# A change to a kernel

A Trainium2 kernel in Tile. Each change is traced through the code before it is run; then its result is given, and at the end why.

## The inputs

From the reference program:

~~~python
D_MODEL = 1024
BATCH = 1
SEQ = 512
DEPTH = 1
HG_WIDTH = D_MODEL // 2
HG_HEAD_DIM = 128
HG_HEADS = HG_WIDTH // HG_HEAD_DIM
ML_WIDTH = D_MODEL - HG_WIDTH
ML_V_DIM = 128
ML_HEADS = ML_WIDTH // ML_V_DIM
ML_QK_DIM = ML_V_DIM // 2
D_MIX = HG_WIDTH + ML_WIDTH
CONV_WIDTH = 4
D_FF = 2816
CHUNK = 64
EPS = 1e-6
SPLIT_SIZES = (HG_WIDTH, HG_WIDTH, HG_WIDTH, HG_WIDTH,
               ML_HEADS * ML_QK_DIM, ML_HEADS * ML_QK_DIM,
               ML_WIDTH, ML_WIDTH,
               ML_HEADS, ML_HEADS)
D_IN = 4 * HG_WIDTH + 2 * ML_HEADS * ML_QK_DIM + 2 * ML_WIDTH + 2 * ML_HEADS
kernel_name = "hymba_hgrn2_mlstm_macaron_sandwich"
_drawn_inputs = setup_inputs
def setup_inputs(seed: int = 0) -> dict:
    key = jax.random.key(seed)
    ks = jax.random.split(key, 16)
    nrm = jax.random.normal
    gate_bias = jnp.concatenate([
        0.1 * nrm(ks[8], (DEPTH, ML_HEADS)),
        jnp.linspace(3.0, 6.0, ML_HEADS)[None, :] + 0.1 * nrm(ks[9], (DEPTH, ML_HEADS))], axis=-1)
    return {
        "x": nrm(ks[0], (BATCH, SEQ, D_MODEL), jnp.float32),
        "norm_pre": 1.0 + 0.05 * nrm(ks[1], (DEPTH, 3, D_MODEL)),
        "norm_post": 1.0 + 0.05 * nrm(ks[2], (DEPTH, 3, D_MODEL)),
        "ffn1_w_in": nrm(ks[3], (DEPTH, D_MODEL, 2 * D_FF)) * D_MODEL ** -0.5,
        "ffn1_w_out": nrm(ks[4], (DEPTH, D_FF, D_MODEL)) * D_FF ** -0.5,
        "w_mix_in": nrm(ks[5], (DEPTH, D_MODEL, D_IN)) * D_MODEL ** -0.5,
        "conv_w": nrm(ks[6], (DEPTH, CONV_WIDTH, 2 * ML_HEADS * ML_QK_DIM)) * CONV_WIDTH ** -0.5,
        "conv_b": 0.02 * nrm(ks[7], (DEPTH, 2 * ML_HEADS * ML_QK_DIM)),
        "mlstm_gate_bias": gate_bias,
        "hgrn_lb_logits": 0.5 * nrm(ks[10], (DEPTH + 1, HG_WIDTH)),
        "hgrn_norm": 1.0 + 0.05 * nrm(ks[11], (DEPTH, HG_WIDTH)),
        "mlstm_norm": 1.0 + 0.05 * nrm(ks[12], (DEPTH, ML_WIDTH)),
        "w_mix_out": nrm(ks[13], (DEPTH, D_MIX, D_MODEL)) * D_MIX ** -0.5,
        "ffn2_w_in": nrm(ks[14], (DEPTH, D_MODEL, 2 * D_FF)) * D_MODEL ** -0.5,
        "ffn2_w_out": nrm(ks[15], (DEPTH, D_FF, D_MODEL)) * D_FF ** -0.5,
    }
def setup_inputs(seed=0):
    import zlib
    import numpy as np
    out = dict(_drawn_inputs(seed))
    spreads = {}
    factors = {'conv_b': 4.876}
    for name, (base, spread) in spreads.items():
        noise = np.random.default_rng([zlib.crc32(name.encode()), seed]).standard_normal(out[name].shape)
        drawn = base * np.exp(spread * noise) if base else spread * noise
        out[name] = __import__('jax').numpy.asarray(drawn.astype(out[name].dtype))
    for name, factor in factors.items():
        out[name] = (out[name] * factor).astype(out[name].dtype)
    return out
~~~

## The kernel

This version passes the check below. Parts that the changes do not touch are left out, as marked.

~~~python
from collections import deque
from contextlib import ExitStack, contextmanager
import concourse.bass as bass
import concourse.tile as tile
from concourse import mybir
from concourse.masks import make_identity
F32 = mybir.dt.float32
F32R = mybir.dt.float32r
AF = mybir.ActivationFunctionType
ALU = mybir.AluOpType
PSUM = bass.MemoryType.PSUM
P = 128
T = 512
D = 1024
FF = 2816
NT = T // P
# ... lines 17 to 19 left out
RAW, WBUF, PAD, LATE, NEXT, FRONT, STEP = 3, 4, 128, 112, 64, 96, 16
# ... lines 21 to 25 left out
NH = 4
W = 512
# ... lines 28 to 72 left out
LIES = {"any": (0, -16, -80, 48), "mix": (-16, 0, -80, 48), "out": (-80, 48, 0, -16)}
# ... lines 74 to 79 left out
        self.key, self.loads, self.rows, self.adds, self.dst, self.sums = key, loads, rows, adds, dst, sums
        self.reads = {key, *(k for pair in adds for k in pair)}
class Layer:
    def __init__(self, ctx, tc, aps):
# ... lines 84 to 86 left out
        pool = lambda name, **kw: ctx.enter_context(tc.tile_pool(name=name, bufs=1, **kw))
# ... lines 88 to 101 left out
        dram = ctx.enter_context(tc.tile_pool(name="sums", bufs=1, space=bass.MemoryType.DRAM))
        self.sums_of = {
            (f, h, k2): dram.tile([P, 4, QUARTER], F32, name=f"{f}sums{h}_{k2}")
            for f in ("f1", "f2") for h in range(2) for k2 in OUT[f][h] if k2 in QUARTERED[f][h]
        }
    def nm(self, s):
        self.uid += 1
        return f"{s}_{self.uid}"
    def ps(self):
        return self.psp.tile([P, 512], F32, tag="ps", bufs=8, name=self.nm("ps"))
    def col(self, n=1):
        return self.sp.tile([P, n], F32, tag=f"col{n}", bufs={1: 12}.get(n, 4), name=self.nm("col"))
    def gain(self, tag, row):
        g = self.cp.tile([P, D], F32, tag=tag, bufs=1, name=self.nm(tag))
        self.nc.sync.dma_start(g, row.broadcast_to([P, D]))
# ... lines 117 to 122 left out
        self.row = self.hf[:, 14:16, :].rearrange("p a t -> p (a t)")
# ... lines 124 to 126 left out
    def gain_row(self, row, h):
        v = slice(512 * h, 512 * h + 512)
        self.nc.sync.dma_start(self.row[0:1, v], row[:, v])
    def gain_pe(self):
        banks = []
        for h in range(2):
            banks.append(self.ps())
            self.nc.tensor.matmul(banks[h], self.ones, self.row[:, 512 * h : 512 * h + 512], start=True, stop=True)
        return banks
    def spin(self, n, x):
        for _ in range(n):
            self.nc.tensor.matmul(self.spare[:, :P], x, x, start=True, stop=True)
    def mm3(self, ps, sh, sl, mh, ml, start, stop, **kw):
        mm = self.nc.tensor.matmul
        mm(ps, sh, mh, start=start, stop=False, **kw)
        mm(ps, sh, ml, start=False, stop=False, **kw)
        mm(ps, sl, mh, start=False, stop=stop, **kw)
# ... lines 144 to 146 left out
    def weights(self, items):
# ... lines 148 to 159 left out
        for ld in order:
            ring = rings.setdefault(ld.ring, [])
            before = ring[-ld.depth] if len(ring) >= ld.depth else None
            at = -1 if before is None else users[before.key][-1]
            ats[ld] = max(at, users[ld.key][0] - ld.ahead, ats[ring[-1]] if ring else -1)
            ring.append(ld)
            if ld.group is not None:
                latest[ld.group] = max(latest.get(ld.group, -1), at)
# ... lines 168 to 190 left out
    def lie(self, kind):
        used = [o for _, o, _ in self.slot.values()]
        at = LIES[kind]
        first = 1 + (kind == "out")
        tries = [(n, d) for n in self.free for d in (at[:first] if n < 2 else at[first - 1 :: -1])]
        for n, d in tries + [(n, d) for d in at[first:] for n in self.free]:
# ... lines 197 to 199 left out
    def split(self):
# ... lines 201 to 203 left out
        _, a, b = raw.shape
# ... lines 205 to 220 left out
        if rows is None:
            nc.scalar.copy(hi, raw)
            yield
            self.low = nc.vector.tensor_tensor(lo, raw, hi.bitcast(F32), op=ALU.subtract)
        else:
            for j in range(a):
                nc.scalar.activation(hi[:, j], raw[:, j], AF.Copy, scale=rows[:, j : j + 1])
            yield
# ... lines 229 to 232 left out
        with self.behind(*self.hold):
            for out, other in it.adds:
                o, c = self.raw[out], self.raw[other]
                late = out[1] >= (HEAD if out[0] == "f1" else 1)
                added = (nc.vector if late else nc.gpsimd).tensor_tensor(o, o, c, op=ALU.add)
# ... lines 238 to 241 left out
        yield
# ... lines 243 to 251 left out
    def feed(self, most=WBUF):
        while self.items and self.alive + sum(not own for _, own in self.ready) < most:
            for _ in self.split():
# ... lines 255 to 265 left out
    def rpow(self, ss, a, b):
# ... lines 267 to 269 left out
        nc.gpsimd.tensor_scalar(m, ss, a, b, op0=ALU.mult, op1=ALU.add)
# ... lines 271 to 278 left out
    def two(self, dst, i, src):
        v = slice((i % 2) * P, (i % 2 + 1) * P)
# ... lines 281 to 285 left out
    def part(self, i, h, src):
        pv = self.turn(src, h)
        v = slice(i * P, (i + 1) * P)
        dst = self.xh[h][:, :, :, v]
        yield
        self.nc.scalar.copy(dst[:, 0], pv)
        yield
        self.nc.vector.tensor_tensor(dst[:, 1], pv, dst[:, 0].bitcast(F32), op=ALU.subtract)
        yield
        self.nc.scalar.copy(self.xf[h][:, :, v], pv)
        yield
    def sums(self, i, src):
        nc = self.nc
        v = slice((i % 2) * P, (i % 2 + 1) * P)
# ... lines 300 to 305 left out
        s1, s2, s3, s4 = self.left["e1"], self.sq[0], self.sq[2], self.sq[1]
        a21, two = self.left["e1"], self.left["e2"]
# ... lines 308 to 314 left out
        yield
# ... lines 316 to 319 left out
        yield
# ... lines 321 to 323 left out
        yield
# ... lines 325 to 327 left out
        yield
        hi(s4, p1)
        lo(s4, p1)
        yield
    def to_s(self, i, src):
        if i < 2:
            for h in range(2):
                g = self.part(i, h, src)
                for _ in range(3):
# ... lines 337 to 343 left out
    def rms(self, parts, scale=1.0, n=2):
# ... lines 345 to 347 left out
        for h in range(n):
            ss, m = self.col(), self.col()
            out = self.junk()[:, : parts[h].shape[1]]
            self.square = nc.scalar.activation(out, parts[h], AF.Square, accum_out=ss)
            nc.gpsimd.tensor_scalar(m, ss, s2 / D, b, op0=ALU.mult, op1=ALU.add)
            b = m
            yield
        r = self.col()
        self.pow = nc.gpsimd.tensor_tensor(r, b, self.nhalf[:, :1], op=ALU.pow)
        yield r
# ... lines 358 to 362 left out
    def root(self, i, turned=False):
        x = self.xs[:, i, :]
        parts = [x[:, :512], x[:, 512:]]
        *_, r = self.rms(parts[::-1] if turned else parts)
# ... lines 367 to 371 left out
    def scaled(self, i, g, r, xn, h):
        v = slice(512 * h, 512 * h + 512)
# ... lines 374 to 378 left out
        for ps, v in pieces:
# ... lines 380 to 383 left out
    def post1(self, i, y, parts, rms, pieces, g, out=None):
        nc = self.nc
        for ps, v in pieces:
# ... lines 387 to 393 left out
        for h, v in (late, (0, y)) if turned else ((0, y), late):
            x = self.xs[:, i, 512 * h : 512 * h + 512]
            with self.behind(*[added] * (turned and added is not None)):
                added = nc.vector.scalar_tensor_tensor(x, v, r, x, op0=ALU.mult, op1=ALU.add)
        self.added = [self.square, added]
    @contextmanager
    def behind(self, *instructions):
        with ExitStack() as stack:
            for i in instructions:
                stack.enter_context(self.tc.issue_after(i.ins))
            yield
    def last(self, mm, ys, pieces, g, after, trans, head, out=lambda i: ()):
# ... lines 406 to 418 left out
    def in_k(self, ps, w, k, hs):
        mm = self.nc.tensor.matmul
        for n, (a, b) in enumerate(((0, 0), (0, 1), (1, 0))):
            for m, (u0, u1) in enumerate(hs):
                mm(
                    ps[:, u0:u1], w[:, a, k, :], self.xop(k, b, u0, u1),
                    start=k + n + m == 0, stop=k == ND - 1 and n == 2, skip_group_check=True,
# ... lines 426 to 429 left out
        (w, ps), (a, b) = self.head[t], ((0, 0), (0, 1), (1, 0))[m]
# ... lines 431 to 453 left out
    def open_ffn(self, ctx, second=False):
        self.after_next, self.c22 = None, []
        self.second, self.filled = second, FILLED2 if second else FILLED
        hp = self.hpool = ctx.enter_context(self.tc.tile_pool(name=self.nm("hp"), bufs=1))
        self.hf = hp.tile([P, NF, T], F32, name=self.nm("hf"))
        self.xf = [self.hf[:, j : j + 2, :].rearrange("p a (b t) -> p (a b) t", t=HALF) for j in (NF - 4, NF - 2)]
        sq = [hp.tile([P, 2 * D + PAD], F32R, tag="s", bufs=3, name=self.nm("sq")) for _ in range(3)]
        self.sq = [self.both(self.place(t, LATE)) for t in sq]
        xq = [self.both(x) for x in self.xh]
        self.stay = [self.place(t, NEXT) for t in sq]
        self.left = {"p1": xq[0], "p2": xq[1], "p4": xq[3], "p5": xq[2], "p6": self.sq[0], "p7": self.sq[2], "p3": self.sq[1]}
# ... lines 465 to 467 left out
        self.hs, self.bank, self.later, self.u, self.had = deque(), {}, deque(), {}, set()
    def prod(self, p, t, feed=True):
# ... lines 470 to 475 left out
        ps = self.bank[into, t] = self.bank.get((into, t)) or self.ps()
        first = into == p and (t < self.filled or p not in ("p6", "p7"))
        wb = self.both(w)
        for n, (b, d) in enumerate(((0, 0), (0, 1), (1, 0))):
            for a in range(2):
                c, v = slice(HALF * a, HALF * (a + 1)), slice(P * a, P * (a + 1))
                for k in range(KH):
                    self.nc.tensor.matmul(
                        ps[:, c], wb[b][:, k, v], left[d][:, k, :],
                        start=first and a + n + k == 0, stop=n == 2 and k == KH - 1, skip_group_check=True,
# ... lines 486 to 488 left out
        self.had.add((p, t))
# ... lines 490 to 493 left out
    def after(self, p, t):
        had, bank, nc = self.had, self.bank, self.nc
# ... lines 496 to 522 left out
        elif p == "p6" and t < self.filled:
            u = self.u[t]
            tt(u, bank["p6", t], u, ALU.add)
# ... lines 526 to 532 left out
        elif p == "p7" and t < self.filled:
            tt(h1, self.two_by(bank["p7", t]), self.two_by(self.u[t]), ALU.add)
        elif p == "p7":
            nc.scalar.copy(h1, self.two_by(bank["p7", t]))
        elif p == "p3" and t < self.filled:
            c12 = bank["p6", t] = bank["p3", t]
            tt(c12, self.u[t], c12, ALU.add)
# ... lines 540 to 544 left out
    def holes(self):
        for _ in range(4):
            self.ps()
    def ffn_head(self, trans):
# ... lines 549 to 551 left out
        for _ in range(2):
# ... lines 553 to 576 left out
    def root_whole(self, i):
# ... lines 578 to 580 left out
        nc.scalar.activation(out, self.xs[:, i, :], AF.Square, accum_out=ss)
        nc.gpsimd.tensor_scalar(m, ss, 1.0 / D, EPS, op0=ALU.mult, op1=ALU.add)
        self.pow = nc.gpsimd.tensor_tensor(r, m, self.nhalf[:, :1], op=ALU.pow)
        return r
    def start(self, gpre):
# ... lines 586 to 588 left out
        v = [slice(512 * h, 512 * h + 512) for h in range(2)]
# ... lines 590 to 679 left out
    def full_split(self):
        for _ in self.split():
# ... lines 682 to 737 left out
    def h_sums(self, k2, stay):
# ... lines 739 to 745 left out
        tt(v[:, 1, 0], v[:, 0, 0], a[:, 1, 0], ALU.add)
        tt(v[:, :, 1], a[:, :, 1], v[:, 1:2, 0].broadcast_to([P, 2, 2, P]), ALU.subtract)
# ... lines 748 to 753 left out
    def sums_ahead(self, f, h, k2, early=False):
# ... lines 755 to 761 left out
        yield
        for a, b, v in ((0, 2, q[:, 0, :1].broadcast_to([P, 2, QUARTER])), (2, 3, to[:, :1]), (3, 4, to[:, 2:3])):
            with self.behind(*([self.selected] if f == "f2" else [])):
                nc.gpsimd.dma_start(to[:, a:b], v, accum_op=ALU.add)
            yield
# ... lines 767 to 772 left out
    def make_sums(self):
        n = min(3, len(self.begun))
        self.making += [self.begun.popleft() for _ in range(n)]
# ... lines 776 to 778 left out
    def ffn_out(self, gpost_row, scale, after, trans, head):
# ... lines 780 to 806 left out
        def plain(C, w, h, i, v, begin):
            hi, lo = ([t[:, kk * 512 : (kk + 1) * 512] if len(t.shape) == 2 else t[:, kk] for kk in range(2)] for t in h)
            c = i // 2
            out = C[i % 2][v][:, QUARTER * c : QUARTER * (c + 1)]
            for kk in range(2):
                for n, (a, b) in enumerate(((hi, 0), (hi, 1), (lo, 0))):
                    mm(
                        out, a[kk][:, i * P : (i + 1) * P], w[:, b, kk, QUARTER * v : QUARTER * (v + 1)],
                        start=begin and c == kk == n == 0, stop=kk == 1 and n == 2, skip_group_check=True,
                    )
        def product(ps, A, B, begin):
            for c in range(2):
                for n, (a, b) in enumerate(((0, 0), (0, 1), (1, 0))):
                    mm(
                        ps[:, QUARTER * c : QUARTER * (c + 1)], A[a][:, c], B[b],
                        start=begin and c == n == 0, stop=n == 2, skip_group_check=True,
                    )
        def quartered(C, M, a, s, begin, early):
# ... lines 825 to 828 left out
            product(C[1][1], A(3), quarter(w, 3), False)
            product(C[1][0], S(3), quarter(w, 2), False)
            self.drop(w)
            v, at = self.pull(), (1, 0, 2, 3)
            if early:
                product(C[0][1], A(2), quarter(v, at[3]), False)
            product(M["p7"], S(0), quarter(v, at[0]), begin)
            product(M["p5"], S(1), quarter(v, at[1]), begin)
            product(M["p6"], S(2), quarter(v, at[2]), begin)
            if not early:
                product(C[0][1], A(2), quarter(v, at[3]), False)
            self.drop(v)
        def common(M, t):
# ... lines 842 to 844 left out
            tt(q, M["p6"], q, ALU.add)
# ... lines 846 to 848 left out
        def add(C, T, u):
            for v in range(2):
                tt(C[u][v], C[u][v], T[u, v], ALU.add)
        def pieces(C, i):
            c = slice(QUARTER * (i // 2), QUARTER * (i // 2 + 1))
            return [(C[i % 2][v][:, c], slice(QUARTER * v, QUARTER * (v + 1))) for v in range(2)]
# ... lines 855 to 859 left out
        for half in range(2):
            C = [[self.ps() for _ in range(2)] for _ in range(2)]
            M, T, left = None, None, len(QF[half])
            for m, k2 in enumerate(OF[half][: PAIRS - LF * half]):
                more(n + 2)
                h, sums = made.popleft()
                if sums:
# ... lines 867 to 869 left out
                    quartered(C, M, h, sums, begin, half and OF[1][m : m + 2] == list(TWICE)[::-1])
                    left -= 1
                    if left == 0:
                        T = common(M, [self.hf[:, j, :] for j in ROWS] if half else [self.st("c") for _ in range(4)])
                else:
                    w = self.pull()
                    more(len(seq) if half and m == PAIRS - LF - 1 else n + 3)
                    for i in (0, 2, 1, 3):
                        for v in range(2):
                            plain(C, w, h, i, v, m == 0)
                        if i > 1 and T and m == PAIRS - 1:
                            add(C, T, i % 2)
# ... lines 882 to 889 left out
            if half == 0:
                ys = [self.post0(pieces(C, i), g, scale) for i in range(NT)]
# ... lines 892 to 897 left out
        hs = [made.popleft()[0] for _ in range(LF)]
        if not self.second:
            self.copies_early()
        add(C, T, 1)
        def chunk(i):
# ... lines 903 to 905 left out
            for v, n in vn:
                plain(C, ws[n], hs[n], i, v, False)
                if v and i == NT - 1:
                    self.drop(ws[n])
                if v and n == LF - 1 and i == 0:
                    add(C, T, 0)
                if n == LF - 1:
                    yield 2 - v
        self.last(chunk, ys, lambda i: pieces(C, i), g, after, trans, head, lambda i: (self.hf[:, 4 + i, :],))
        self.holes()
    def fill(self, n):
        for _ in range(n):
# ... lines 918 to 926 left out
    def job_f(self, name, then):
        w, ps = self.pull(), self.ps()
        if name in ("conv0", "conv1", "conv2", "conv3"):
            self.make_sums()
        for k in range(ND):
            self.in_k(ps, w, k, [(0, HALF), (HALF, T)])
            if k < ND - 1:
                yield
        self.drop(w)
        then(ps)
        self.got.add(name)
        yield
# ... lines 939 to 941 left out
    def job_t(self, name, then):
        acc = [self.ps() for _ in range(NT)]
        for k2 in range(ND // 2):
# ... lines 945 to 947 left out
            for i in range(NT):
                for kk in range(2):
                    self.t_mm(acc[i], w, 2 * k2 + kk, kk, i)
                    if kk == 0:
                        yield
                if i == NT - 1:
                    self.drop(w)
                if k2 == ND // 2 - 1:
                    then(i, acc[i])
                    if i == NT - 1:
                        self.got.add(name)
                yield
# ... lines 960 to 977 left out
    def ffn_items(self, name, w_in, w_out):
# ... lines 979 to 983 left out
        for t in range(1 - second, PAIRS):
# ... lines 985 to 992 left out
            for at, o, i in ((("p5", t), "a", "d"), (("p6", t), "a", "c"), (v1, "a", "b"), (v3, "b", "d")):
                adds.setdefault(at, []).append(((name, t, o), (name, t, i)))
# ... lines 995 to 1032 left out
    def lower_bound(self):
        nc, mc = self.nc, self.cp
# ... lines 1035 to 1042 left out
        nc.vector.tensor_tensor(e1, e0, e1, op=ALU.add)
        nc.vector.reciprocal(e1, e1)
        self.lb = mc.tile([P, 4], F32, name="lb")
        nc.vector.tensor_tensor(self.lb, e0, e1, op=ALU.mult)
        self.oml = mc.tile([P, 4], F32, name="oml")
        nc.vector.tensor_scalar(self.oml, self.lb, -1.0, 1.0, op0=ALU.mult, op1=ALU.add)
    def small_params(self):
        nc = self.nc
        mc = self.cp
# ... lines 1052 to 1059 left out
        self.gb = mc.tile([36, 1], F32, name="gb")
# ... lines 1061 to 1065 left out
        self.tiny = mc.tile([P, 1], F32, name="tiny")
        self.one = mc.tile([P, 1], F32, name="one")
# ... lines 1068 to 1070 left out
    def masks(self, mc, mb):
# ... lines 1072 to 1087 left out
        self.sel = mc.tile([36, 6, P], F32R, name="selr")
# ... lines 1089 to 1097 left out
    def forget_gates(self, mb):
# ... lines 1099 to 1111 left out
        for p, f in enumerate(fs):
            for a in range(2):
                h = 2 * p + a
                nc.vector.tensor_scalar(
                    f[:, a], f[:, a], self.oml[:, h : h + 1], self.lb[:, h : h + 1], op0=ALU.mult, op1=ALU.add
                )
            kk = mb.tile([P, 2, T], F32, tag="kk", bufs=2, name=self.nm("kk"))
            nc.vector.tensor_scalar(kk, f, -1.0, 1.0, op0=ALU.mult, op1=ALU.add)
# ... lines 1120 to 1122 left out
        for p, f in enumerate(fs):
            G = mb.tile([P, 2, T], F32, tag="G", bufs=2, name=self.nm("G"))
            for a in range(2):
                for c in range(NT):
                    s = slice(c * P, (c + 1) * P)
                    nc.vector.tensor_tensor_scan(G[:, a, s], self.one.broadcast_to([P, P]), f[:, a, s], 0.0, op0=ALU.mult, op1=ALU.add)
# ... lines 1129 to 1132 left out
    def hgrn_decays(self, p):
# ... lines 1134 to 1146 left out
        nc.vector.tensor_tensor(chunks(d), end.broadcast_to([P, 8, P]), chunks(H), op=ALU.subtract)
# ... lines 1148 to 1160 left out
    def hgrn_level(self, p, n, ke):
# ... lines 1162 to 1168 left out
        if c > 1:
            el = self.st("el")
            el3 = el.rearrange("p (b c) -> p b c", c=c)
            ref = blk(G)[:, :, 0, c - 1 : c].broadcast_to([P, 512 // c, c])
# ... lines 1173 to 1176 left out
        else:
            nc.vector.tensor_scalar(qe3, blk(kk)[:, :, 1, :], -1.0, 1.0, op0=ALU.mult, op1=ALU.add)
        yield
# ... lines 1180 to 1182 left out
        yield
        sc = self.ps()
        if c == 1:
            nc.tensor.matmul(sc, self.one.broadcast_to([P, P]), qe, start=True, stop=True)
# ... lines 1187 to 1191 left out
        yield
        r = self.rows(c)
        so = self.sT[:, 8 * p : 8 * p + 8, :].rearrange("p n (b two c) -> p n b two c", two=2, c=c)[:, :, :, 1, :]
        mk = self.mask[:, n : n + 1, :].broadcast_to([P, 8, 64]).rearrange("p n (b c) -> p n b c", c=c)
        nc.vector.copy_predicated(so[:r], mk[:r], sc.rearrange("p (n b c) -> p n b c", n=8, c=c)[:r])
        yield
    def hgrn_levels(self, p, kes, per, then=lambda: None):
# ... lines 1199 to 1227 left out
    def hgrn_diag(self, p):
        nc = self.nc
        for a in range(2):
            sc = self.ps()
            for c in range(NT):
                s = slice(c * P, (c + 1) * P)
                nc.tensor.matmul(sc[:, s], self.kk[p][:, a, s], self.q[p][:, a, s], start=True, stop=True)
            h = 2 * p + a
            nc.vector.copy_predicated(
                self.sT[:, 4 * h : 4 * h + 4, :], self.eye[:, None, :].broadcast_to([P, NT, P]), sc.rearrange("p (n s) -> p n s", s=P)
            )
    def hgrn_states(self):
        nc = self.nc
        banks = [self.ps() for _ in range(NT - 1)]
        for c, ps in enumerate(banks):
            for h in range(NH):
# ... lines 1244 to 1246 left out
        for c, ps in enumerate(banks):
            if c == 0:
                nc.vector.tensor_copy(self.S[:, :, 0, :], ps.rearrange("p (h v) -> p h v", h=NH))
            else:
                for h in range(NH):
                    nc.vector.scalar_tensor_tensor(
                        self.S[:, h, c, :], self.S[:, h, c - 1, :], self.eend[:, 4 * h + c : 4 * h + c + 1],
                        ps[:, h * P : (h + 1) * P], op0=ALU.mult, op1=ALU.add,
                    )
            self.fill(2)
    def gate_weights(self, mc, mb):
# ... lines 1258 to 1267 left out
    def job_rows(self):
        ps = self.ps()[:100]
        self.make_sums()
        for k in range(ND):
            for n in range(2):
                for m in range(2):
                    v = slice(HALF * m, HALF * (m + 1))
                    self.nc.tensor.matmul(
                        ps[:, v], self.gw[:, k, :], self.xop(k, n, HALF * m, HALF * (m + 1)),
                        start=k + n + m == 0, stop=k == ND - 1 and n == 1, skip_group_check=True,
                    )
            if k % 2 == 1 and k < ND - 1:
                yield
        self.z = self.mb.tile([36, 2, T], F32, tag="tmp", bufs=1, name="z")
        self.nc.scalar.copy(self.z[:, 1], ps[64:100])
        self.nc.vector.scalar_tensor_tensor(self.z[:, 0], ps[0:36], self.gb, self.z[:, 1], op0=ALU.add, op1=ALU.add)
        self.got.add("rows")
        yield
    def gate_rows(self, mc):
# ... lines 1287 to 1294 left out
        self.fill(3)
        nc.vector.scalar_tensor_tensor(lf, x, 0.0, lf, op0=ALU.min, op1=ALU.subtract)
        nc.vector.tensor_tensor_scan(B, self.one[32:36].broadcast_to([4, T]), lf, 0.0, op0=ALU.mult, op1=ALU.add)
        nc.vector.tensor_copy(b, B)
        nc.vector.tensor_tensor(i, i, b, op=ALU.subtract)
        nc.vector.tensor_tensor_scan(M, i, i, 0.0, op0=ALU.max, op1=ALU.max)
        self.fill(3)
        nm = mc.tile([36, T], F32R, name="nm2")
        nc.gpsimd.memset(nm.bitcast(I32), 0)
        nc.vector.tensor_scalar(nm[0:4], M, -1.0, None, op0=ALU.mult)
        nc.vector.scalar_tensor_tensor(nm[32:36], M, -1.0, nm[0:4].bitcast(F32), op0=ALU.mult, op1=ALU.subtract)
        self.nm2 = nm
        nc.vector.tensor_tensor(b, b, M, op=ALU.add)
        nc.scalar.activation(b, b, AF.Exp, scale=-1.0)
        self.fill(1)
        def by_tokens():
            pt = self.ps()
            for c in range(NT):
                s = slice(c * P, (c + 1) * P)
                nc.tensor.transpose(pt[:, 4 * c : 4 * c + 4], i[:, s], self.ident[:4, :4])
                nc.tensor.transpose(pt[:, 16 + 4 * c : 20 + 4 * c], b[:, s], self.ident[:4, :4])
            self.aT = mc.tile([P, NT, NH], F32, name="aT")
            self.emT = mc.tile([P, NT, NH], F32, name="emT")
            nc.vector.tensor_copy(self.aT, pt[:, 0:16].rearrange("p (c h) -> p c h", c=NT))
            nc.vector.tensor_copy(self.emT, pt[:, 16:32].rearrange("p (c h) -> p c h", c=NT))
        return by_tokens
    def neg_m(self, n):
        ps = self.ps()
        mm = self.nc.tensor.matmul
        mm(ps, self.sel[:, n, :], self.nm2, start=True, stop=True)
        return ps
    def conv(self, n, ps):
        nc = self.nc
        x = self.st("cx")
        nc.scalar.copy(x, ps)
        tap = lambda j: self.prm[:, 4 * j + n : 4 * j + n + 1]
        y = self.qk[:, n, :]
        nc.vector.tensor_scalar(y, x, tap(3), self.prm[:, 16 + n : 17 + n], op0=ALU.mult, op1=ALU.add)
        for j in range(3):
            s = 3 - j
            nc.vector.scalar_tensor_tensor(y[:, s:], x[:, : T - s], tap(j), y[:, s:], op0=ALU.mult, op1=ALU.add)
    def mlstm_head(self, h):
        nc = self.nc
        nm = self.neg_m(h)
        nm4 = nm.rearrange("p (c t) -> p c t", c=NT)
        e = self.st("e")
        e4 = e.rearrange("p (c t) -> p c t", c=NT)
        nc.vector.tensor_tensor(e4, nm4, self.aT[:, :, h : h + 1].broadcast_to([P, NT, P]), op=ALU.add)
        nc.vector.tensor_copy(self.nend[:, h, :].rearrange("p (c o) -> p c o", o=1), nm4[:, :, P - 1 : P])
        nc.vector.tensor_scalar(e, e, 0.0, None, op0=ALU.min)
        nc.scalar.activation(e, e, AF.Exp)
        nc.gpsimd.affine_select(
            e4, e4, pattern=[[0, NT], [1, P]], compare_op=ALU.is_ge, fill=0.0, base=0, channel_multiplier=-1
        )
        yield
        o = 64 * (h % 2)
        sc = self.ps()
        for c in range(NT):
            s = slice(c * P, (c + 1) * P)
            nc.tensor.matmul(sc[:, s], self.qk[o : o + 64, 2 + h // 2, s], self.qk[o : o + 64, h // 2, s], start=True, stop=True)
            yield
        nc.vector.scalar_tensor_tensor(self.pT[:, h, :], sc, 0.125, e, op0=ALU.mult, op1=ALU.mult)
        yield
    def mlstm_scores(self, mc):
        nc = self.nc
        self.nend = mc.tile([P, NH, NT], F32, name="nend")
        self.pT = mc.tile([P, NH, T], F32, name="pT")
        H = [self.mlstm_head(h) for h in range(NH)]
        next(H[0])
        next(H[1])
        for h in range(0, NH, 2):
            self.fill(3)
            for g in H[h + 2 : h + 4]:
                next(g)
            self.fill(3)
            for _ in range(NT + 1):
                next(H[h])
                next(H[h + 1])
        w = mc.tile([P, NT, NH], F32, name="w")
        nc.vector.tensor_tensor(w, self.aT, self.nend.rearrange("p h c -> p c h"), op=ALU.add)
# ... lines 1375 to 1382 stand in the diff
            ns = self.st("ns")
            nc.scalar.copy(ns, nm)
            n4 = ns.rearrange("p (c t) -> p c t", c=NT)
            d = self.st("dq", 3 * P)
            nc.vector.tensor_tensor(
                d.rearrange("p (c t) -> p c t", c=3), n4[:, 1:, :], n4[:, :3, P - 1 : P].broadcast_to([P, 3, P]), op=ALU.subtract
            )
            nc.scalar.activation(d, d, AF.Exp)
            dc = self.col(2)
            nc.vector.tensor_tensor(
                dc.rearrange("p (c o) -> p c o", o=1), n4[:, 1:3, P - 1 : P], n4[:, 0:2, P - 1 : P], op=ALU.subtract
            )
            nc.scalar.activation(dc, dc, AF.Exp)
            dcs.append(dc)
            wp = self.col(8)[:, :6]
            nc.vector.tensor_copy(wp.rearrange("p (c a) -> p c a", a=2), w[:, :3, 2 * p : 2 * p + 2])
            pt = self.ps()
            for c in range(3):
                nc.tensor.transpose(pt[:, c * P : (c + 1) * P], self.qk[:, 2 + p, c * P : (c + 1) * P], self.ident)
            nc.vector.tensor_tensor(
                self.kw[:, p].rearrange("p c (a d) -> p (c a) d", a=2),
                pt[:, : 3 * P].rearrange("p (n d) -> p n d", d=64),
                wp[:, :, None].broadcast_to([P, 6, 64]),
                op=ALU.mult,
            )
            nc.vector.scalar_tensor_tensor(self.qdm[:, p, :], self.qk[:, p, P:], 0.125, d, op0=ALU.mult, op1=ALU.mult)
            self.fill(3)
        banks = {}
        for c in range(3):
            for p in range(2):
# ... lines 1413 to 1433 stand in the diff
        ph = self.ps()
        for h in range(NH):
            o = ph[:, h * P : (h + 1) * P]
            nc.tensor.matmul(o, self.sT[:, 4 * h + c, :], self.vh[:, c, h, :], start=True, stop=c == 0)
            if c:
                nc.tensor.matmul(o, self.qd[:, h, (c - 1) * P : c * P], self.S[:, h, c - 1, :], start=False, stop=True)
        sq = self.sp.tile([P, 512], F32, tag="junk", bufs=1, name=self.nm("sq"))
        nc.scalar.activation(sq, ph, AF.Square)
        yield
        ss = self.col(4)
        nc.vector.tensor_reduce(ss, sq.rearrange("p (h v) -> p h v", h=4), axis=mybir.AxisListType.X, op=ALU.add)
        f = self.rpow(ss, 1.0 / P, EPS)
        yield
        y = self.y[:, c, :W]
        for h in range(NH):
            v = slice(h * P, (h + 1) * P)
            nc.vector.scalar_tensor_tensor(y[:, v], ph[:, v], f[:, h : h + 1], y[:, v], op0=ALU.mult, op1=ALU.mult)
        yield
    def mlstm_values(self, c):
        nc = self.nc
        s = slice(c * P, (c + 1) * P)
        pm = []
# ... lines 1456 to 1465 stand in the diff
        for p in range(2):
            nc.scalar.activation(sq[:, 256 * p : 256 * p + 256].rearrange("p (a v) -> p a v", a=2), pm[p][:, :, :P], AF.Square)
        yield
        for p in range(2):
            nc.vector.tensor_copy(den[:, 2 * p : 2 * p + 2].rearrange("p (a o) -> p a o", o=1), pm[p][:, :, P : P + 1])
        nc.vector.tensor_reduce(ss, sq.rearrange("p (h v) -> p h v", h=4), axis=mybir.AxisListType.X, op=ALU.add)
        nc.vector.scalar_tensor_tensor(ab, den, -1.0, den, op0=ALU.mult, op1=ALU.max)
        nc.vector.tensor_tensor(ab, ab, self.emT[:, c, :], op=ALU.max)
        nc.vector.reciprocal(r, ab)
        nc.vector.tensor_tensor(ss, ss, r, op=ALU.mult)
        nc.vector.tensor_tensor(ss, ss, r, op=ALU.mult)
        f = self.rpow(ss, 1.0 / P, EPS)
        nc.gpsimd.tensor_tensor(f, f, r, op=ALU.mult)
        yield
        for p in range(2):
            nc.vector.tensor_tensor(
                self.y[:, c, W + 256 * p : W + 256 * p + 256].rearrange("p (a v) -> p a v", a=2),
                pm[p][:, :, :P],
                f[:, 2 * p : 2 * p + 2].rearrange("p (a o) -> p a o", o=1).broadcast_to([P, 2, P]),
                op=ALU.mult,
            )
        yield
    def chunks(self, make, n):
        G = [make(c) for c in range(NT)]
        for s in range(NT + 2):
            for back in (2, 1, 0):
                if 0 <= s - back < NT:
                    next(G[s - back])
            self.fill(n)
    def mixer(self):
        nc, tc = self.nc, self.tc
        self.got, self.jobs = set(), deque()
        self.sums_due("f2", AHEAD, EARLY)
        with tc.tile_pool(name="ma", bufs=1) as ma:
            self.vh = ma.tile([P, NT, NH, P], F32, name="vh")
            self.vm = ma.tile([P, NT, NH, 129], F32, name="vm")
            self.qk = ma.tile([P, NT, T], F32, name="qk")
            self.sT = ma.tile([P, 16, P], F32, name="sT")
            self.qd = ma.tile([P, NH, 3 * P], F32, name="qd")
            self.kdt = ma.tile([P, NH, 3 * P], F32, name="kdt")
            self.S = self.kdt.rearrange("p h (c v) -> p h c v", v=P)
            self.eend = ma.tile([P, 16], F32, name="eend")
            with tc.tile_pool(name="mb", bufs=1) as mb:
                self.mb = mb
                kes = [mb.tile([P, 2, T], F32, name=f"ke{n}") for n in range(2)]
                self.q = [mb.tile([P, 2, T], F32, tag="q", bufs=2, name=f"q{p}") for p in range(2)]
                qps = {}
                for n in range(NH):
                    self.jobs.append(self.job_f(f"hq{n}", lambda ps, n=n: qps.__setitem__(n, ps)))
                for n in range(4):
                    self.jobs.append(self.job_f(f"conv{n}", lambda ps, n=n: self.conv(n, ps)))
                self.jobs.append(self.job_rows())
                self.jobs.append(self.job_t("hi", lambda i, ps: nc.scalar.copy(self.vh[:, i].rearrange("p h v -> p (h v)"), ps)))
                self.jobs.append(
                    self.job_t("mv", lambda i, ps: nc.scalar.copy(self.vm[:, i, :, :P], ps.rearrange("p (h v) -> p h v", h=NH)))
                )
                with tc.issue_after(self.pow.ins):
                    self.gate_weights(ma, mb)
                self.forget_gates(mb)
                for ke in kes:
                    nc.scalar.copy(ke, self.kk[0])
                with tc.issue_after(self.pow.ins):
                    nc.gpsimd.memset(self.sT, 0.0)
                    self.masks(ma, mb)
                    nc.gpsimd.memset(self.vm[:, :, :, P : P + 1], 1.0)
                self.until("hq3")
                for n in range(NH):
                    nc.scalar.activation(self.q[n // 2][:, n % 2], qps[n], AF.Silu)
                self.hgrn_levels(0, kes, FILL[0])
                self.until("rows")
                nc.scalar.activation(self.qk, self.qk, AF.Silu)
                self.hgrn_levels(1, kes, FILL[1], self.gate_rows(ma))
            with tc.tile_pool(name="mc", bufs=1) as mc:
                self.y = mc.tile([P, NT, D], F32, name="y")
                self.jobs.append(self.job_t("hg", lambda i, ps: nc.scalar.activation(self.y[:, i, :W], ps, AF.Silu)))
                self.until("hi")
                self.hgrn_states()
                self.mlstm_scores(mc)
                self.jobs.append(self.job_t("mo", self.gate_mo))
                self.chunks(self.mlstm_values, FILL[2])
                self.until("hg")
                self.chunks(self.hgrn_values, FILL[3])
                self.until("mo")
                for i in range(NT):
                    self.to_t(i, self.y[:, i], (0,))
                self.mix_out0()
    def gate_mo(self, i, ps):
        nc = self.nc
        g = self.st("mo")
        nc.scalar.activation(g, ps, AF.Sigmoid)
        y = self.y[:, i, W:]
        nc.vector.tensor_tensor(y, y, g, op=ALU.mult)
    def mix_out0(self):
        self.g = self.gain("gpost", self.norm_post[0][1:2, :])
        acc = [self.ps() for _ in range(NT)]
        self.ys = []
        for part in range(2):
            ws = [self.pull() for _ in range(2)]
            for i in range(NT):
                if part:
                    self.to_t(i, self.y[:, i], (1,))
                for n, w in enumerate(ws):
                    for kk in range(2):
                        self.t_mm(acc[i], w, 2 * (2 * part + n) + kk, kk, i)
                if part:
                    self.ys.append(self.post0([(acc[i], slice(0, 512))], self.g, 1.0))
            for w in ws:
                self.drop(w)
    def mix_out1(self, *then):
        acc = [self.ps() for _ in range(NT)]
        ws = [self.pull() for _ in range(4)]
        def mm4(i):
            for k2, w in enumerate(ws):
# ... lines 1579 to 1582 left out
                yield 3 - k2
        self.last(mm4, self.ys, lambda i: [(acc[i], slice(0, 512))], self.g, *then)
def layer(tc, aps):
    with ExitStack() as ctx:
# ... lines 1587 to 1595 left out
        def norm(i, row=None):
# ... lines 1597 to 1611 left out
        def store(i):
            for h in range(2):
                v = slice(512 * h, 512 * h + 512)
                nc.sync.dma_start(out[0, i * P : (i + 1) * P, v], L.xs[:, i, v])
        with ExitStack() as f1:
            L.open_ffn(f1)
            with tc.manual_schedule():
                first = L.start_loads()
                L.warm()
                for i in range(NT):
                    for h in range(2):
                        v = slice(512 * h, 512 * h + 512)
# ... lines 1624 to 1667 left out
~~~

## The check

Each version is built for the chip and then run in the instruction-level simulator with its race detector on. The run must end, and the outputs must be finite and agree with the reference within bounds. A version can fail by a data race, a semaphore race, a deadlock, NaN or inf, wrong values, a read of memory that it has not written, or a refusal by the build. The simulator fills memory that was never written with NaN and refuses most reads of bytes that still belong to an earlier tile. Tile gives a tile its slot at its first write; tiles of one tag take their slots in the order in which the code first writes them, while other ready work may be reordered; a deadlock over slots is found when the kernel is built. The race detector takes semaphore waits and drains, with what follows from them, as order. Queue order serves between TensorE's matmuls and transposes, except in the row-tile case below; on another engine it does not order a compute instruction's write after an earlier compute instruction's read, whatever the distance. It also counts as data races, when nothing orders them, two engines on one PSUM bank and 32-partition quadrant, reads included; two matmuls from different row tiles of one tiling mode into one bank and quadrant; and two Pool instructions in which different Q7 cores both read or both write the same 16 partitions, the cores being counted from each operand's start partition. A wait on an engine's compute instruction covers its earlier compute instructions. Most reads of SBUF or PSUM bytes last written under another tensor's name are refused, padding included.

## Change 1, to the kernel above

~~~diff
--- before.py
+++ after.py
@@ -1375,8 +1375,7 @@
         nc.scalar.activation(w, w, AF.Exp)
         self.qdm = mc.tile([P, 2, 3 * P], F32, name="qdm")
         self.kw = mc.tile([P, 2, 3, P], F32, name="kw")
-        self.C = mc.tile([P, 2, 3, 258], F32, name="C")
-        nc.gpsimd.memset(self.C, 0.0)
+        self.C = mc.tile([P, 2, 3, 129], F32, name="C")
         dcs = []
         for p in range(2):
             nm = self.neg_m(4 + p)
@@ -1413,21 +1412,19 @@
                 if c < 2:
                     for at in ((0, p), (1, p)) if c == 0 else ((2, p),):
                         ps = banks[at] = self.ps()
-                        nc.tensor.matmul(
-                            ps[:, :258], self.kw[:, p, at[0], :],
-                            self.vm[:, at[0], 2 * p : 2 * p + 2, :].rearrange("p a v -> p (a v)"), start=True, stop=True,
-                        )
+                        for a in range(2):
+                            r = slice(64 * a, 64 * a + 64)
+                            nc.tensor.matmul(
+                                ps[r, :129], self.kw[:, p, at[0], r], self.vm[:, at[0], 2 * p + a, :], start=True, stop=True
+                            )
             for p in range(2):
                 ps = banks[c, p]
-                for a in range(2):
-                    r = slice(64 * a, 64 * a + 64)
-                    v = slice(129 * a, 129 * a + 129)
-                    if c == 0:
-                        nc.vector.tensor_copy(self.C[r, p, 0, v], ps[r, v])
-                    else:
-                        nc.vector.scalar_tensor_tensor(
-                            self.C[r, p, c, v], self.C[r, p, c - 1, v], dcs[p][r, c - 1 : c], ps[r, v], op0=ALU.mult, op1=ALU.add
-                        )
+                if c == 0:
+                    nc.vector.tensor_copy(self.C[:, p, 0], ps[:, :129])
+                else:
+                    nc.vector.scalar_tensor_tensor(
+                        self.C[:, p, c], self.C[:, p, c - 1], dcs[p][:, c - 1 : c], ps[:, :129], op0=ALU.mult, op1=ALU.add
+                    )
             self.fill(2)
     def hgrn_values(self, c):
         nc = self.nc
@@ -1456,10 +1453,12 @@
         for p in range(2):
             ps = self.ps()
             if c:
-                nc.tensor.matmul(ps[:, :258], self.qdm[:, p, (c - 1) * P : c * P], self.C[:, p, c - 1, :], start=True, stop=False)
+                for a in range(2):
+                    r, o = slice(64 * a, 64 * a + 64), ps[:, 129 * a : 129 * a + 129]
+                    nc.tensor.matmul(o, self.qdm[r, p, (c - 1) * P : c * P], self.C[r, p, c - 1, :], start=True, stop=False)
             for a in range(2):
                 o = ps[:, 129 * a : 129 * a + 129]
-                nc.tensor.matmul(o, self.pT[:, 2 * p + a, s], self.vm[:, c, 2 * p + a, :], start=c == 0, stop=c == 0 or a == 1)
+                nc.tensor.matmul(o, self.pT[:, 2 * p + a, s], self.vm[:, c, 2 * p + a, :], start=c == 0, stop=True)
             pm.append(ps[:, :258].rearrange("p (a v) -> p a v", a=2))
         sq = self.sp.tile([P, 512], F32, tag="junk", bufs=1, name=self.nm("sq"))
         den, ab, ss, r = self.col(4), self.col(4), self.col(4), self.col(4)
~~~

### Trace

1. The diff in order.
 - Hunk 1: `self.C` in pool `mc` goes from [P, 2, 3, 258] to [P, 2, 3, 129] F32, and its Pool memset goes.
 - Hunk 2a: each state product, formerly one matmul into `ps[:, :258]`, becomes two into `ps[r, :129]`, with `r` = 0:64 and 64:128, the stationary operand being `self.kw[:, p, at[0], r]`.
 - Hunk 2b: the VectorE update of `self.C` becomes one instruction over 128 partitions per pair, with scalar `dcs[p][:, c - 1 : c]`.
 - Hunk 3a: in `mlstm_values`, for `c` > 0, one matmul over K=128 into `ps[:, :258]` becomes two over K=64, into columns 0:129 and 129:258 of one `ps`.
 - Hunk 3b: the `pT` matmuls get `stop=True` always, with `start=c == 0` unchanged.

2. Hunk 1. Bytes per partition fall from 2·3·258·4 = 6192 to 2·3·129·4 = 3096, so space only shrinks. Does any read now see bytes that the memset used to fill? The old layout held two off-diagonal blocks (head a's rows against the other head's columns) that only the memset wrote. The new tile has no such blocks. Writes: for c=0, `tensor_copy(self.C[:, p, 0], ps[:, :129])`; for c=1 and 2, `scalar_tensor_tensor(self.C[:, p, c], ...)`. With p=0 and 1 these are all six [P, 129] planes. `mlstm_values(c)` reads plane c-1, that is planes 0, 1 and 2 for c = 1, 2, 3. Every byte read is written first under the name C. Nothing printed waits on the memset for another purpose. Closed.

3. Hunk 2a, indices. `self.kw[:, p]` is written through `"p c (a d) -> p (c a) d"` with a=2, so head a of the pair occupies columns 64a:64a+64 of plane `at[0]`. The slice `r` takes exactly those columns. The moving operand `self.vm[:, at[0], 2 * p + a, :]` is [P, 129] for head 2p+a. The output is therefore 64 rows (key dimension of head a) by 129 columns, at partitions 64a. Shapes agree: stationary [128, 64], moving [128, 129], output [64, 129]. 129 fp32 fit one bank.

4. Hunk 2a, PSUM. The two matmuls of one pair share a bank. Does the second `start=True` clear the first's bits, or do the two collide? The first writes partitions 0-63 (quadrants 0 and 1), the second 64-127 (quadrants 2 and 3). The Trainium skill's PSUM page says a `first_mm` clears the bank only over the quadrants the matmul writes, so the groups are independent; each is also a single start-and-stop matmul. Both contract over all 128 rows, so they differ by column tile, not row tile, and that page allows different column tiles in one bank on disjoint partitions. Closed.

5. Bank bookkeeping. At c=0 the keys (0, p) and (1, p) are made; at c=1, (2, p); at c=2, none. The update at c reads `banks[c, p]`: (0, ·), (1, ·), (2, ·), all present. The number of `self.ps()` calls is unchanged, so slot order under tag "ps" is unchanged too.

6. Hunk 2b. `ps[:, :129]` has all 128 partitions written by the two matmuls before the copy, and Tile tracks that read after write. For c=1 the update reads plane 0, `dcs[p][:, 0:1]` and PSUM; for c=2, plane 1 and `dcs[p][:, 1:2]`. `dc = self.col(2)` is [P, 2], filled on all partitions by the subtraction of `n4[:, 1:3, ...]`, then by Exp. The instruction has one PSUM tensor input (`ps`) and one SBUF tensor input starting at partition 0, plus a pointer scalar at partition 0, so quadrants match. Legal. Each row 64a+d gets its own head's decay as before. Closed.

7. Hunk 3a, operands. For a=0: stationary `self.qdm[0:64, p, ...]`, moving `self.C[0:64, p, c - 1, :]`. For a=1: partitions 64:128 of both. Start partitions agree within each matmul, K=64, M=128, N=129. Both read written data. The math is right: each head uses its own 64 key rows. By the TensorE page, the row tile follows from where the operands start in SBUF, so the first matmul sits on row tile 0 and the second on row tile 64, with one tiling mode (64 rows by 128 columns).

8. Where do those outputs go? `o = ps[:, 129 * a : 129 * a + 129]` for one `ps = self.ps()`, which is one [P, 512] F32 bank. At c=1, p=0: matmul a=0 writes columns 0-128 of the bank on partitions 0-127; matmul a=1 writes columns 129-257 of the same bank on the same four quadrants. Is there any order between them? They follow each other directly on TensorE, the operands being ready together (`qdm` and `C` are complete before), and no printed instruction, wait or drain stands between. Disjoint columns do not help: the hazard is by bank and quadrant. The PSUM page states that two TensorE writes from different row tiles of one tiling mode into one bank × quadrant raise the collision, and queue order, the only order left between TensorE instructions, does not serve across row tiles. Tile's bank tracking orders pairs of different engines, and two TensorE writes get queue order only. The check counts this as a data race. The same pair occurs for p=1, and again at c=2 and c=3: six pairs in all, none at c=0.

9. Contrast with `mlstm_head`, which also uses row tiles 0 and 64 (`o = 64 * (h % 2)`) and interleaves two heads. Each head takes its own `sc = self.ps()`, so the two row tiles never share a bank there. That separation is missing in the changed lines.

10. Hunk 3a and 3b, accumulation bits. Trip c=1, p=0: a=0 with `start=True` sets the bits of columns 0-128 in all four quadrants. Then a=1 with `start=True` clears the bits of the whole bank in those four quadrants and sets only columns 129-257. Next, `pT` for a=0 runs with `start=c == 0`, False, on columns 0-128: bits clear, so it overwrites and the inter-chunk term of the even head is lost. `pT` for a=1 finds its bits set and adds correctly. So heads 0 and 2 lose their state contribution in chunks 1 to 3, and the column 128 denominator with it. That is finite but wrong, a second fault on every schedule. At c=0 the two `start=True` writes are each complete, so nothing is lost.

11. The group opened by a=0 with `stop=False` is still open when a=1 starts in the same bank, and these calls do not pass `skip_group_check`. What that check does is not in the printed lines, so no verdict is built on it. The `pT` matmuls contract over 128 rows, a different tiling mode from the K=64 pair, so they do not add a same-mode row-tile pair.

12. Ranking. Hunks 1 and 2 hold. Hunk 3 has two certain faults: the unordered row-tile writes of step 8, met at the second matmul of chunk 1 while the detector watches, and the lost partial sum of step 10, lost at the `pT` matmul that follows. The first is met earlier. The forecast is a data race on the PSUM bank in `mlstm_values`, with wrong values standing behind it.

Verdict before the run: it fails with a data race (chance of passing: 2 in 100).

### Result

The version failed with a data race.

~~~text
PsumBankConflict: PSUM bank conflict (core 0): PE WRITE(ps_483_5924) and the earlier PE WRITE(ps_483_5924) both use PSUM bank 1, partitions 0-31, and nothing orders them: the earlier instruction is PE instruction #3995 and engine PE is only synchronized with PE instructions through #3970. PSUM collision: two Tensor Engine matmuls from different row tiles (stationary operands at SBUF partitions 0 and 64, tiling mode 64x128) write the same PSUM bank quadrant (partitions 0-127 and 0-127) without ordering. The PE array runs different row tiles of one tiling mode concurrently; on trn2 this is NRT error 1004 (PSUM_COLLISION) at 4 or more fp32 columns per matmul and silently wrong sums at 1-2 columns.
Prior Instruction I-5925 :  PE Matmult wait:S[DVE_49]>=535 out=[dt.float32@ps_483_5924_set:[[512, 128], [1, 129]]] in=[dt.float32@C_5786_set:[[774, 64], [1, 129]], dt.float32@qdm_5784_set:[[768, 64], [1, 128]]] start_tensor_calc=True stop_tensor_calc=False tile_size=(64, 128) tile_position=(0, 0) 
Current Instruction I-5926 :  PE Matmult out=[dt.float32@ps_483_5924_set+129:[[512, 128], [1, 129]]] in=[dt.float32@C_5786_set+49536:[[774, 64], [1, 129]], dt.float32@qdm_5784_set+49152:[[768, 64], [1, 128]]] start_tensor_calc=True stop_tensor_calc=False tile_size=(64, 128) tile_position=(64, 0) 
~~~

## Trying a fix

Step 8 found this race: I-5925 and I-5926 are its a=0 and a=1 matmuls, tile positions (0, 0) and (64, 0), columns 0 and 129 of `ps_483_5924`. This repair keeps one row tile per bank without more banks, and completes each group for step 10.

~~~diff
--- before.py
+++ after.py
@@ -1451,21 +1451,20 @@
         s = slice(c * P, (c + 1) * P)
         pm = []
-        for p in range(2):
+        for a in range(2):
             ps = self.ps()
-            if c:
-                for a in range(2):
-                    r, o = slice(64 * a, 64 * a + 64), ps[:, 129 * a : 129 * a + 129]
+            r = slice(64 * a, 64 * a + 64)
+            for p in range(2):
+                o = ps[:, 129 * p : 129 * p + 129]
+                if c:
                     nc.tensor.matmul(o, self.qdm[r, p, (c - 1) * P : c * P], self.C[r, p, c - 1, :], start=True, stop=False)
-            for a in range(2):
-                o = ps[:, 129 * a : 129 * a + 129]
                 nc.tensor.matmul(o, self.pT[:, 2 * p + a, s], self.vm[:, c, 2 * p + a, :], start=c == 0, stop=True)
             pm.append(ps[:, :258].rearrange("p (a v) -> p a v", a=2))
         sq = self.sp.tile([P, 512], F32, tag="junk", bufs=1, name=self.nm("sq"))
         den, ab, ss, r = self.col(4), self.col(4), self.col(4), self.col(4)
-        for p in range(2):
-            nc.scalar.activation(sq[:, 256 * p : 256 * p + 256].rearrange("p (a v) -> p a v", a=2), pm[p][:, :, :P], AF.Square)
-        yield
-        for p in range(2):
-            nc.vector.tensor_copy(den[:, 2 * p : 2 * p + 2].rearrange("p (a o) -> p a o", o=1), pm[p][:, :, P : P + 1])
+        for a in range(2):
+            nc.scalar.activation(sq.rearrange("p (b a v) -> p b a v", a=2, v=P)[:, :, a, :], pm[a][:, :, :P], AF.Square)
+        yield
+        for a in range(2):
+            nc.vector.tensor_copy(den.rearrange("p (b a) -> p b a", a=2)[:, :, a : a + 1], pm[a][:, :, P : P + 1])
         nc.vector.tensor_reduce(ss, sq.rearrange("p (h v) -> p h v", h=4), axis=mybir.AxisListType.X, op=ALU.add)
         nc.vector.scalar_tensor_tensor(ab, den, -1.0, den, op0=ALU.mult, op1=ALU.max)
@@ -1477,9 +1476,9 @@
         nc.gpsimd.tensor_tensor(f, f, r, op=ALU.mult)
         yield
-        for p in range(2):
+        for a in range(2):
             nc.vector.tensor_tensor(
-                self.y[:, c, W + 256 * p : W + 256 * p + 256].rearrange("p (a v) -> p a v", a=2),
-                pm[p][:, :, :P],
-                f[:, 2 * p : 2 * p + 2].rearrange("p (a o) -> p a o", o=1).broadcast_to([P, 2, P]),
+                self.y[:, c, W:].rearrange("p (b a v) -> p b a v", a=2, v=P)[:, :, a, :],
+                pm[a][:, :, :P],
+                f[:, 0:4].rearrange("p (b a) -> p b a", a=2)[:, :, a : a + 1].broadcast_to([P, 2, P]),
                 op=ALU.mult,
             )
~~~

Bank `a` now holds heads `a` and 2+`a`, so all its K=64 matmuls start at partition 64`a`. Each state product is followed at once by its `pT` product, the pattern of `hgrn_values`, so a later `start=True` finds the earlier group complete. Two banks per chunk remain. The strided views put head 2`p`+`a` back in its place in `sq`, `den`, `f` and `self.y`. The remaining risk is a view refused by the build or a head misplaced. Chance of passing: 88 in 100.

The patched version passed the check.

The run confirms that giving each row tile its own bank cures the race, and the agreeing outputs bear out the strided views and the mended groups together, not each alone; the patched version was not run on a chip. Making TensorE wait for the first product before the second would also have ordered the pair, so one bank per row tile is the choice of this repair and not the only one. The patch writes no wait and the compact `self.C` stays. Given up is the direct succession of the K=64 products from different row tiles, since `pT` products now stand between them. No other printed place needs mending.

## Why change 1 failed

By the Trainium skill's PSUM page and the message, queue order does not protect two row tiles of one tiling mode in one bank and quadrant. Before the change one K=128 matmul into `ps[:, :258]` made no row-tile pair. A chip would be harmed: at 129 columns the page records error 1004, though this kernel was not run there.

The trace in hindsight. Step 8 decided it, and its count holds: two pairs in each of chunks 1 to 3, six in all. Steps 7 and 12 hold too, on the tiling mode and on chunk 1 as the place.

Step 10's second fault was not run to comparison. The PSUM page supports it, and the patched version lacks it, since each state product is followed by its `pT` product before the next `start=True` in that bank.

On step 11, the message shows that the build did not refuse the open group, since the failing version reached the simulator without `skip_group_check`; what else that check does stays open. Step 6's remark on each head's decay rests partly on the left-out filling of `self.sel`.

To carry over. When matmuls run on different row tiles of one tiling mode, as when one over 128 rows is split into two over 64 rows at partitions 0 and 64, check that they write different PSUM banks or quadrants, or that more than queue order stands between them, and that a second `start=True` does not clear an open group's bits in the same bank and quadrants.
